# A change to a kernel

A Trainium2 kernel in Tile. Each change is traced through the code before it is run; then its result is given, and at the end why.

## The inputs

From the reference program:

~~~python
D_MODEL = 1024
BATCH = 1
SEQ = 1024
DEPTH = 1
MEM_LEN = 256
N_MIXERS = 4
GROUP_WIDTH = D_MODEL // N_MIXERS
DIL_HEADS = 4
DIL_HEAD_DIM = GROUP_WIDTH // DIL_HEADS
DIL_BRANCHES = ((128, 1), (512, 4), (2048, 16))
ATTN_BLOCK = 128
RET_HEADS = 4
RET_DK = GROUP_WIDTH // RET_HEADS
RET_DV = GROUP_WIDTH // RET_HEADS
RET_CHUNK = 128
GLA_HEADS = 4
GLA_DV = GROUP_WIDTH // GLA_HEADS
GLA_DK = GLA_DV // 2
GLA_GATE_RANK = 16
GLA_TAU = 16.0
GLA_CHUNK = 64
S5_CH = 16
S5_GROUPS = GROUP_WIDTH // S5_CH
S5_STATE = 64
S5_DT_MIN = 1e-3
S5_DT_MAX = 1e-1
MEM_HEADS = 4
MEM_HEAD_DIM = D_MODEL // MEM_HEADS
D_FF = (8 * D_MODEL + 767) // 768 * 256
DEEPNORM_ALPHA = (2 * DEPTH) ** 0.25
DEEPNORM_BETA = (8 * DEPTH) ** -0.25
LN_EPS = 1e-5
NEG_INF = -1e30
D_IN = sum(IN_SIZES)
kernel_name = 'hybrid_dilated_ret_gla_s5_block'
_first_inputs = setup_inputs
_narrow_inputs = setup_inputs
~~~

The reference program's inputs, by name, type and shape:

~~~text
x: float32 [1, 1024, 1024]
mem: float32 [1, 256, 1024]
w_in: float32 [1, 1024, 2832]
ret_gn_g: float32 [1, 256]
gla_w_gate: float32 [1, 16, 128]
gla_b_gate: float32 [1, 128]
gla_gn_g: float32 [1, 256]
s5_a_re: float32 [1, 16, 64]
s5_a_im: float32 [1, 16, 64]
s5_log_dt: float32 [1, 16]
s5_b_re: float32 [1, 16, 64, 16]
s5_b_im: float32 [1, 16, 64, 16]
s5_c_re: float32 [1, 16, 16, 64]
s5_c_im: float32 [1, 16, 16, 64]
s5_d: float32 [1, 16, 16]
s5_w_glu: float32 [1, 256, 256]
s5_b_glu: float32 [1, 256]
w_mix_out: float32 [1, 1024, 1024]
ln_mix_g: float32 [1, 1024]
ln_mix_b: float32 [1, 1024]
w_mem_q: float32 [1, 1024, 1024]
w_mem_kv: float32 [1, 1024, 2048]
w_mem_o: float32 [1, 1024, 1024]
ln_mem_g: float32 [1, 1024]
ln_mem_b: float32 [1, 1024]
w_ff_gate: float32 [1, 1024, 2816]
w_ff_up: float32 [1, 1024, 2816]
w_ff_down: float32 [1, 2816, 1024]
ln_ff_g: float32 [1, 1024]
ln_ff_b: float32 [1, 1024]
~~~

## The kernel

This version passes the check below. Parts that the changes do not touch are left out, as marked.

~~~python
import math
from contextlib import ExitStack
import numpy as np
import concourse.bass as bass
import concourse.tile as tile
from concourse import mybir
F32 = mybir.dt.float32
F32R = mybir.dt.float32r
I32 = mybir.dt.int32
U8 = mybir.dt.uint8
AF = mybir.ActivationFunctionType
ALU = mybir.AluOpType
PSUM = bass.MemoryType.PSUM
P = 128
S = 1024
NT = S // P
D = 1024
KC = D // P
DFF = 2816
NFF = DFF // P
# ... lines 21 to 60 stand in the diff
        mm(out, l[0], r[1], start=False, stop=False)
        mm(out, l[1], r[0], start=False, stop=stop)
# ... lines 63 to 71 stand in the diff
        t = self.small(s + "t", [P, n])
        nc.vector.tensor_scalar(out=y.bitcast(I32), in0=v.bitcast(I32), scalar1=1, scalar2=None,
                                op0=ALU.logical_shift_right)
        nc.vector.tensor_scalar(out=y.bitcast(I32), in0=y.bitcast(I32), scalar1=-1.0, scalar2=1597463007.0,
                                op0=ALU.mult, op1=ALU.add)
        for _ in range(3):
            nc.vector.tensor_tensor(out=t, in0=y, in1=y, op=ALU.mult)
            nc.vector.tensor_tensor(out=t, in0=t, in1=v, op=ALU.mult)
            nc.vector.tensor_scalar(out=t, in0=t, scalar1=-0.5, scalar2=1.5, op0=ALU.mult, op1=ALU.add)
            nc.vector.tensor_tensor(out=y, in0=y, in1=t, op=ALU.mult)
# ... lines 82 to 88 stand in the diff
        st = self.small("lnst", [P, 2, 6])
        for i in range(2):
            nc.vector.bn_stats(out=st[:, i, :], in_=x[:, i * 512:(i + 1) * 512])
        mv = self.small("lnmv", [P, 2])
        nc.vector.bn_aggr(out=mv, in_=st.rearrange("p a b -> p (a b)"))
        v = self.small("lnv", [P, 1])
        nc.vector.tensor_scalar(out=v, in0=mv[:, 1:2], scalar1=EPS, scalar2=None, op0=ALU.add)
        rs = self.rsqrt(v, 1, "ln")
        nc.vector.scalar_tensor_tensor(out=x, in0=x, scalar=mv[:, 0:1], in1=g, op0=ALU.subtract, op1=ALU.mult)
        nc.vector.scalar_tensor_tensor(out=x, in0=x, scalar=rs, in1=b, op0=ALU.mult, op1=ALU.add)
    def transpose_x(self, x, dst, tt):
        nc = self.nc
        c0 = (tt % 4) * P
        for q in range(2):
            ps = self.ps.tile([P, 4, P], F32, tag="tr", name=self.nm("xt"), bufs=2)
# ... lines 104 to 106 left out
            for kp in range(2):
                o = 2 * q + kp
                src = ps[:, 2 * kp:2 * kp + 2, :]
                hi = dst[0][o].rearrange("p (k t) -> p k t", k=2)[:, :, c0:c0 + P]
                lo = dst[1][o].rearrange("p (k t) -> p k t", k=2)[:, :, c0:c0 + P]
                self.split(hi, lo, src)
    def new_xT(self, s):
        return [[self.big(s, F32R) for _ in range(4)] for _ in range(2)]
    @staticmethod
    def kT(xT, k):
        return [xT[i][k // 2][:, (k % 2) * 512:(k % 2) * 512 + 512] for i in range(2)]
    def mem_kv(self):
# ... lines 119 to 126 stand in the diff
            m[1].append(lo)
        def mem(k):
            return [m[i][k // 4][:, (k % 4) * 256:(k % 4) * 256 + 256] for i in range(2)]
        self.KT = [[self.big("KT", F32R) for _ in range(2)] for _ in range(2)]
        self.V = [[self.big("V", F32R) for _ in range(2)] for _ in range(2)]
        for f in range(8):
            w = self.loadw(self.a["w_kT"][f])
            ps = self.ps.tile([P, 256], F32, tag="ps", name=self.nm("kt"))
            for k in range(KC):
                self.mm3(ps, [x[:, k * P:(k + 1) * P] for x in w], mem(k), k == 0, k == KC - 1)
            sl = slice((f % 4) * 256, (f % 4) * 256 + 256)
            self.split(self.KT[0][f // 4][:, sl], self.KT[1][f // 4][:, sl], ps)
        for cg in range(2):
            ps = [self.ps.tile([P, 512], F32, tag="ps", name=self.nm("v")) for _ in range(2)]
            for kp in range(4):
                w = self.loadw(self.a["w_v"][cg, kp])
                for kk in range(2):
                    k = 2 * kp + kk
                    for mt in range(2):
                        self.mm3(ps[mt], [x[:, mt * P:(mt + 1) * P] for x in mem(k)],
                                 [x[:, kk * 512:(kk + 1) * 512] for x in w], k == 0, k == KC - 1)
            for mt in range(2):
                sl = slice(cg * 512, (cg + 1) * 512)
                self.split(self.V[0][mt][:, sl], self.V[1][mt][:, sl], ps[mt])
    def token_major(self, wname, lhs, tts, g, b, then=None):
        nc = self.nc
        for cgs in ((0,), (1,), (2, 3)):
            w = {cg: [self.loadw(self.a[wname][cg, i]) for i in range(2)] for cg in cgs}
            for tt in tts:
                for cg in cgs:
                    ps = self.ps.tile([P, 256], F32, tag="ps", name=self.nm("tm"))
                    for k in range(KC):
                        r = [x[:, (k % 4) * 256:(k % 4) * 256 + 256] for x in w[cg][k // 4]]
                        self.mm3(ps, lhs(k, tt), r, k == 0, k == KC - 1)
                    o = self.X[tt][:, cg * 256:(cg + 1) * 256]
                    nc.vector.scalar_tensor_tensor(out=o, in0=o, scalar=ALPHA, in1=ps, op0=ALU.mult, op1=ALU.add)
                if 3 in cgs:
                    self.layer_norm(self.X[tt], g, b)
                    if then:
                        then(tt)
    def mix(self, y):
# ... lines 168 to 174 stand in the diff
            return [x[:, (tt % 4) * P:(tt % 4 + 1) * P] for x in self.kT(y[tt // 4], k)]
        def then(tt):
            if tt == 3:
                xT[0] = self.new_xT("x1T")
                for t in range(4):
                    self.transpose_x(self.X[t], xT[0], t)
        self.token_major("w_mix", lhs, range(NT), g, b, then)
        return xT
    def mem_heads(self, xT):
        nc = self.nc
        oT = [[], []]
        for h in range(4):
# ... lines 187 to 189 left out
                ps = self.ps.tile([P, 512], F32, tag="ps", name=self.nm("q"))
# ... lines 191 to 194 left out
            for tp in range(2):
                ps = self.ps.tile([P, 2, 256], F32, tag="ps", name=self.nm("s"))
                for t in range(2):
                    c0 = (2 * tp + t) * P
# ... lines 199 to 216 left out
            pT = [self.big("pT", F32R) for _ in range(2)]
            for mt in range(2):
                ps = self.ps.tile([P, 4, P], F32, tag="tr", name=self.nm("pt"), bufs=2)
# ... lines 220 to 226 left out
                ps = self.ps.tile([P, 512], F32, tag="ps", name=self.nm("pv"))
# ... lines 228 to 235 left out
    def mem_out(self, oT, hf, g, b, then=None):
# ... lines 237 to 255 left out
    def ffn(self, xT, out):
# ... lines 257 to 259 left out
        for fs in groups:
            hT = []
            for f in fs:
                acc = {}
# ... lines 264 to 266 left out
                        ps = self.ps.tile([P, 512], F32, tag="ps", name=self.nm("gu"))
# ... lines 268 to 271 left out
                hh, hl = self.big("hTh", F32R), self.big("hTl", F32R)
                for hf in range(2):
# ... lines 274 to 276 left out
                    sl = slice(hf * 512, (hf + 1) * 512)
# ... lines 278 to 280 left out
            first, last = fs is groups[0], fs is groups[-1]
            for tt in range(NT):
                for nh in range(2):
                    ps = self.ps.tile([P, 512], F32, tag="ps", name=self.nm("dn"))
                    for i in range(len(hT)):
                        self.mm3(ps, [x[:, tt * P:(tt + 1) * P] for x in hT[i]],
                                 [x[:, nh * 512:(nh + 1) * 512] for x in wd[i]], i == 0, i == len(hT) - 1)
                    o = self.X[tt][:, nh * 512:(nh + 1) * 512]
                    if first:
# ... lines 290 to 293 left out
                if last:
                    self.layer_norm(self.X[tt], g, b)
                    nc.sync.dma_start(out[tt], self.X[tt])
# ... lines 297 to 303 stand in the diff
            sl = slice(hf * 512, (hf + 1) * 512)
            self.split(self.xh[k][:, sl], self.xl[k][:, sl], raw[:, sl])
    def xm(self, k, sl):
        return [self.xh[k][:, sl], self.xl[k][:, sl]]
    def proj_first(self, ps0):
        nc = self.nc
        self.load_x()
        acc = [[ps0.tile([P, 512], F32, tag="p0", name=self.nm("p0")) for _ in range(2)] for _ in range(4)]
        for kp in range(4):
            self.load_xk(2 * kp, nc.scalar)
            w = self.loadw(self.a["w_p0"][kp])
            self.load_xk(2 * kp + 1, nc.scalar)
            for kk in range(2):
                k = 2 * kp + kk
                for f in range(4):
# ... lines 319 to 352 stand in the diff
        w = [self.loadw(self.a[name][i][:, :min(c, KC - c * i) * n], min(c, KC - c * i) * n)
             for i in range(-(-KC // c))]
        out = [self.big(s) for _ in range(2)]
        for tt in range(NT):
            ps = self.ps.tile([P, n], F32, tag="ps", name=self.nm(s))
            for k in range(KC):
                self.mm3(ps, self.xm(k, slice(tt * P, (tt + 1) * P)),
                         [x[:, (k % c) * n:(k % c + 1) * n] for x in w[k // c]], k == 0, k == KC - 1)
            self.copy(out[tt // 4][:, (tt % 4) * 256:(tt % 4 + 1) * 256], ps[:, :256])
            if n > 256:
                self.copy(self.glow[:, tt, :], ps[:, 256:])
        return [out[tt // 4][:, (tt % 4) * 256:(tt % 4 + 1) * 256] for tt in range(NT)]
    def dilated(self, f, q, k, v):
        nc = self.nc
        Z = []
        for h in range(2):
            z = self.big("Z")
            nc.sync.dma_start(z, self.a["dil_bias"][2 * f + h])
            Z.append(z)
        pb, tb = [self.big("dp") for _ in range(2)], [self.big("dpT") for _ in range(2)]
# ... lines 373 to 387 stand in the diff
                                               scale=0.125, scalar=-3e38, op0=ALU.add, op1=ALU.max, accum_out=m)
                nc.vector.tensor_scalar(out=m, in0=m, scalar1=-1.0, scalar2=None, op0=ALU.mult)
                nc.scalar.activation(out=p[:, :n], in_=p[:, :n], func=AF.Exp, bias=m, scale=1.0,
                                     accum_out=l[:, h:h + 1])
                for b0 in range(0, i + 1, 4):
                    b1 = min(i + 1, b0 + 4)
                    t = self.ps.tile([P, 4, P], F32, tag="tr", name=self.nm("dt"), bufs=2)
# ... lines 395 to 407 stand in the diff
        return y
    def silu_gate(self, g, gn):
        nc = self.nc
        for f in range(2):
            for hf in range(2):
                x = g[f][:, hf * 512:(hf + 1) * 512]
                t = self.half("gate")
# ... lines 415 to 418 left out
    def head_norm(self, o, gate, y, tt, scale=None):
# ... lines 420 to 432 left out
        if scale is not None:
            nc.vector.tensor_tensor(out=rs, in0=rs, in1=scale[0], op=ALU.mult)
        on = self.half("hn")
        for h in range(4):
            nc.vector.tensor_scalar(out=on[:, h * 64:(h + 1) * 64], in0=o[h], scalar1=mv[:, h, 0:1],
                                    scalar2=rs[:, h:h + 1], op0=ALU.subtract, op1=ALU.mult)
        t = self.ps.tile([P, 4, P], F32, tag="tr", name=self.nm("hy"), bufs=2)
        for f in range(2):
            nc.tensor.transpose(t[:, f, :], on[:, f * P:(f + 1) * P], self.ident)
            sl = slice(tt * P, (tt + 1) * P)
            nc.vector.tensor_tensor(out=y[f][:, sl], in0=t[:, f, :], in1=gate[f][:, sl], op=ALU.mult)
# ... lines 444 to 455 stand in the diff
            t = self.ps.tile([P, 4, P], F32, tag="tr", name=self.nm("rk"), bufs=2)
            for f in range(2):
                nc.tensor.transpose(t[:, f, :], k[f][:, tt * P:(tt + 1) * P], self.ident)
            o = kdt[tt // 4][:, (tt % 4) * 256:(tt % 4 + 1) * 256]
            nc.vector.tensor_tensor(out=o.rearrange("p (h d) -> p h d", h=4),
                                    in0=t[:, :2, :].rearrange("p a (b d) -> p (a b) d", b=2),
                                    in1=kd.unsqueeze(2).to_broadcast([P, 4, 64]), op=ALU.mult)
# ... lines 463 to 470 left out
        for tt in range(NT):
            sl = slice(tt * P, (tt + 1) * P)
            s = self.ps.tile([P, 2, 512], F32, tag="pd", name=self.nm("rs"), bufs=2)
# ... lines 474 to 480 left out
            o = self.ps.tile([P, 2, 512], F32, tag="pd", name=self.nm("ro"), bufs=2)
# ... lines 482 to 491 left out
    def gla(self, q, k, v, g):
        nc = self.nc
        gate = self.silu_gate(g, self.gn_gla)
        gT = self.big("glowT")
        for i in range(2):
            t = self.ps.tile([P, 4, P], F32, tag="tr", name=self.nm("gt"), bufs=2)
            for j in range(4):
                nc.tensor.transpose(t[:16, j, :], self.glow[:, 4 * i + j, :], self.ident)
            self.copy(gT[:16, i * 512:(i + 1) * 512], t[:16].rearrange("p a b -> p (a b)"))
        wg, bg = self.gla_w, self.gla_b
        la, b = self.big("la"), self.big("lb")
        for i in range(2):
            ps = self.ps.tile([P, 512], F32, tag="ps", name=self.nm("gz"))
            sl = slice(i * 512, (i + 1) * 512)
            nc.tensor.matmul(ps, wg, gT[:16, sl], start=True, stop=True)
            z = self.half("gz")
            nc.scalar.activation(out=z, in_=ps, func=AF.Abs, bias=bg, scale=1.0)
# ... lines 509 to 524 stand in the diff
                                           op0=ALU.mult, op1=ALU.mult)
# ... lines 526 to 530 left out
        dcy = self.small("gdcy", [P, 16], bufs=1)
        nc.scalar.activation(out=dcy, in_=b3[:, :, 63], func=AF.Exp, scale=1.0 / 16)
        nc.vector.tensor_tensor(out=la.rearrange("p (c n) -> p c n", n=64), in0=bl.to_broadcast([P, 16, 64]),
                                in1=b3, op=ALU.subtract)
        nc.scalar.activation(out=la, in_=la, func=AF.Exp, scale=1.0 / 16)
        nc.vector.tensor_tensor(out=kd, in0=la, in1=k, op=ALU.mult)
        kdt = self.big("gkdt")
        for i in range(2):
            t = self.ps.tile([P, 4, P], F32, tag="tr", name=self.nm("gk"), bufs=2)
            for j in range(4):
                c = (4 * i + j) * P
                nc.tensor.transpose(t[:, j, :], kd[:, c:c + P], self.ident)
# ... lines 543 to 549 stand in the diff
            u = (c % 2) * 512 + tt * 64
# ... lines 551 to 555 left out
            nc.vector.scalar_tensor_tensor(out=R[:, c * 64 + 64:c * 64 + 128], in0=R[:, c * 64:c * 64 + 64],
                                           scalar=dcy[:, c:c + 1], in1=U[:, u:u + 64],
# ... lines 558 to 564 stand in the diff
            for h in range(4):
                r = slice(64 * (h // 2), 64 * (h // 2) + 64)
                nc.tensor.matmul(s[:, h // 2, (h % 2) * P:(h % 2 + 1) * P], ke[r, sl], qi[h % 2][r, sl],
                                 start=True, stop=True)
            w = att[:, (tt % 2) * 512:(tt % 2) * 512 + 512]
            nc.vector.copy_predicated(out=w.rearrange("p (a n) -> p a n", a=2),
                                      mask=self.gla_mask.rearrange("p (a n) -> p a n", a=2), data=s[:, :, :256])
            o = self.ps.tile([P, 2, 512], F32, tag="pd", name=self.nm("go"), bufs=2)
            oh = [o[:, h // 2, (h % 2) * 64:(h % 2) * 64 + 64] for h in range(4)]
            for h in range(4):
                r = slice(64 * (h // 2), 64 * (h // 2) + 64)
                nc.tensor.matmul(oh[h], w[:, h * P:(h + 1) * P], v[tt][:, h * 64:(h + 1) * 64],
                                 start=True, stop=False)
                for e in range(2):
                    c = 2 * tt + e
                    nc.tensor.matmul(oh[h][64 * e:64 * e + 64], qi[h % 2][r, c * 64:c * 64 + 64],
                                     R[r, c * 64:c * 64 + 64], start=False, stop=True,
                                     tile_position=(64 * (h // 2), 64 * e))
            self.head_norm(oh, gate, y, tt)
        return y
# ... lines 585 to 591 stand in the diff
        v.tensor_scalar(out=k, in0=x, scalar1=1.4426950408889634, scalar2=M, op0=ALU.mult, op1=ALU.add)
        v.tensor_scalar(out=k, in0=k, scalar1=M, scalar2=None, op0=ALU.subtract)
        v.scalar_tensor_tensor(out=r, in0=k, scalar=-0.693359375, in1=x, op0=ALU.mult, op1=ALU.add)
        v.scalar_tensor_tensor(out=r, in0=k, scalar=2.12194440e-4, in1=r, op0=ALU.mult, op1=ALU.add)
# ... lines 596 to 609 stand in the diff
        v.tensor_tensor(out=ph, in0=ph, in1=sn, op=ALU.add)
        v.tensor_scalar(out=sn, in0=ph, scalar1=M, scalar2=M, op0=ALU.add, op1=ALU.subtract)
        v.tensor_tensor(out=ph, in0=ph, in1=sn, op=ALU.subtract)
        v.scalar_tensor_tensor(out=cs, in0=ph, scalar=-1.0, in1=ph, op0=ALU.mult, op1=ALU.max)
        self.nc.scalar.activation(out=sn, in_=ph, func=AF.Sin, scale=6.283185)
        self.nc.scalar.activation(out=cs, in_=cs, func=AF.Sin, scale=-6.283185, bias=self.halfpi)
# ... lines 616 to 622 stand in the diff
        dt = self.exp_precise(dt, 8, "xa")
# ... lines 624 to 626 left out
        v.tensor_scalar(out=k, in0=k, scalar1=M, scalar2=None, op0=ALU.subtract)
        c1 = 6.28125
        c2 = float(np.float32(np.round((2 * math.pi - c1) * 2 ** 20) / 2 ** 20))
        c3 = 2 * math.pi - c1 - c2
        for c in (c1, c2, c3):
            v.scalar_tensor_tensor(out=th, in0=k, scalar=-c, in1=th, op0=ALU.mult, op1=ALU.add)
        v.tensor_scalar(out=f, in0=th, scalar1=0.15915494309189535, scalar2=None, op0=ALU.mult)
        fh, fl = t("fh", 8), t("fl", 8)
# ... lines 635 to 643 left out
        ph, sn, cs = t("ph", 8, 9), t("sn", 8, 9), t("cs", 8, 9)
        bc = lambda x: x.unsqueeze(2).to_broadcast([P, 8, 9])
# ... lines 646 to 654 left out
        v.reciprocal(out=den, in_=den)
# ... lines 656 to 674 left out
        c0 = [t("c0r", 8, 32), t("c0i", 8, 32)]
# ... lines 676 to 681 left out
        self.s5 = dict(pr=pr, pi=pi, rp=rp, fh=fh, fl=fl, bb=bb, c=[cr, ci], c0=c0)
    def s5_powers(self, src, t0, j0, neg, s):
        nc, v = self.nc, self.nc.vector
        pr, pi = [self.s5[q][:, j0:j0 + 4, t0:t0 + 8].unsqueeze(3).to_broadcast([P, 4, 8, 16]) for q in ("pr", "pi")]
        xr, xi = [src[i][:, j0:j0 + 4, :].unsqueeze(2).to_broadcast([P, 4, 8, 16]) for i in range(2)]
        out = []
        for i in range(2):
# ... lines 689 to 691 left out
            v.tensor_tensor(out=a4, in0=pr, in1=(xr, xi)[i], op=ALU.mult)
# ... lines 693 to 699 stand in the diff
                if i == 0:
                    v.tensor_tensor(out=o, in0=a4[r], in1=b4[r], op=ALU.subtract)
                elif neg:
                    v.scalar_tensor_tensor(out=o, in0=a4[r], scalar=-1.0, in1=b4[r], op0=ALU.mult, op1=ALU.subtract)
                else:
                    v.tensor_tensor(out=o, in0=a4[r], in1=b4[r], op=ALU.add)
            out.append(w)
        return out
    def s5_half(self, h):
        nc, v = self.nc, self.nc.vector
        B = self.s5b
        j0 = 4 * h
        su = self.su[h]
        su3 = su.rearrange("p (s c) -> p s c", c=P)
        Dt = []
        for jj in range(4):
# ... lines 716 to 722 stand in the diff
            Dt.append(d3)
        W = self.s5_powers(self.s5["bb"], 0, j0, False, B["W"])
        Cp = self.s5_powers(self.s5["c"], 1, j0, True, B["C"])
        Vw = []
        for i in range(2):
            o = B["V"][i]
            for b in range(2):
                t = self.ps.tile([P, 4, P], F32, tag="tr", name=self.nm("sV"), bufs=2)
                for q in range(4):
                    c = (4 * b + q) * P
                    nc.tensor.transpose(t[:, q, :], W[i][:, c:c + P], self.ident)
                self.copy(o[:, b * 512:(b + 1) * 512], t.rearrange("p a b -> p (a b)"))
            Vw.append(o)
        kp = self.ps.tile([P, 4, 2, 32], F32, tag="ps", name=self.nm("sK"))
        for jj in range(4):
            for dd in range(2):
                for i in range(2):
                    c = (2 * jj + dd) * P
                    nc.tensor.matmul(kp[:, jj, dd, :], W[i][:, c:c + P], self.s5["c0"][i][:, j0 + jj, :],
# ... lines 742 to 745 left out
        ph, rot = B["t"], B["rot"]
        r3 = lambda q: q.rearrange("p (j c) -> p j c", c=P)
# ... lines 748 to 754 stand in the diff
                for dd in range(2):
# ... lines 756 to 758 left out
        z, zz = B["z"], ph
        zr, zi, ta, tb = r3(z[:, :512]), r3(z[:, 512:]), r3(zz[:, :512]), r3(zz[:, 512:])
        tt = lambda o, a, b, op: v.tensor_tensor(out=o, in0=a, in1=b, op=op)
        tt(zr, cs, vp[0], ALU.mult)
        tt(ta, sn, vp[1], ALU.mult)
# ... lines 764 to 779 left out
        lo, hi = slice(0, P - 1), slice(1, P)
# ... lines 781 to 786 left out
        X = [xr, xi]
        C4d = [q.rearrange("p (j t i) -> p j t i", j=4, t=8) for q in Cp]
        g2 = B["g"][h]
        for tq in range(2):
            yp = self.ps.tile([P, 4, P], F32, tag="ps", name=self.nm("sy"))
# ... lines 792 to 796 left out
            for t in range(4):
                for i in range(2):
                    for jj in range(4):
                        nc.tensor.matmul(yp[32 * jj:32 * jj + 32, t, :], C4d[i][:, jj, 4 * tq + t, :],
                                         X[i][:, jj, :], start=False, stop=i == 1 and t == 3, tile_position=(0, 32 * jj))
            sl = slice(tq * 512, (tq + 1) * 512)
            yv, u = self.half("s5y"), self.half("s5u")
            v.scalar_tensor_tensor(out=yv, in0=su[:, sl], scalar=self.s5d[:, h:h + 1],
# ... lines 805 to 809 left out
            v.scalar_tensor_tensor(out=g2[:, sl], in0=u, scalar=1.0, in1=yv, op0=ALU.add, op1=ALU.mult)
        return g2
    def s5_glu(self, g2):
        nc, v = self.nc, self.nc.vector
        y = [self.big("yd") for _ in range(2)]
        for f in range(2):
            gq = self.s5b["C"][f]
            v.tensor_scalar(out=gq, in0=g2[f], scalar1=0.25, scalar2=None, op0=ALU.mult)
            for tq in range(2):
                sl = slice(tq * 512, (tq + 1) * 512)
                ps = self.ps.tile([P, 512], F32, tag="ps", name=self.nm("glu"))
                for k in range(2):
                    nc.tensor.matmul(ps, self.wglu[:, k, f * P:(f + 1) * P], g2[k][:, sl], start=k == 0, stop=k == 1)
                th = self.half("s5t")
                nc.scalar.activation(out=th, in_=ps, func=AF.Tanh, bias=self.bglu[:, f:f + 1], scale=0.25)
                v.scalar_tensor_tensor(out=y[f].rearrange("p (c t) -> p t c", t=8)[:, 4 * tq:4 * tq + 4, :],
                                       in0=th.rearrange("p (t c) -> p t c", c=P), scalar=1.0,
                                       in1=gq[:, sl].rearrange("p (t c) -> p t c", c=P), op0=ALU.add, op1=ALU.mult)
# ... lines 828 to 865 stand in the diff
        rv = self.proj_v("w_rv", "rv", 256)
        rq = [self.proj_fm(6 + i, "rq") for i in range(2)]
        rg = [self.proj_fm(10 + i, "rg") for i in range(2)]
        yb = self.retention(rq, rk, rv, rg)
        return ya + yb + yc + yd
    def split_y(self, y):
        out = [self.new_xT("yT"), self.new_xT("yT")]
        for hf in range(2):
            for k in (0, 1, 4, 5, 6, 7, 2, 3):
                h, l = self.kT(out[hf], k)
                self.split(h, l, y[k][:, hf * 512:(hf + 1) * 512])
# ... lines 877 to 893 stand in the diff
    return np.concatenate([w[k * P:(k + 1) * P, c0:c0 + n] for k in ks], axis=1)
def tables():
# ... lines 896 to 901 left out
    f["dil_bias"] = np.stack(z)
# ... lines 903 to 905 left out
    order = [lg[h] for h in (0, 2, 1, 3)]
    hh = 2 * np.arange(2)[None, :] + np.arange(P)[:, None] // 64
# ... lines 908 to 916 left out
def host(i):
# ... lines 918 to 927 left out
    for nm, src in (("w_mix", "w_mix_out"), ("w_o", "w_mem_o")):
        w = np.asarray(i[src])[0]
        f[nm] = np.stack([np.stack([chunks_k(w, c * 256, 256, range(4 * h, 4 * h + 4)) for h in range(2)])
                          for c in range(4)])
    for nm, src in (("w_q", "w_mem_q"), ("w_gate", "w_ff_gate"), ("w_up", "w_ff_up")):
        w = np.asarray(i[src])[0]
        f[nm] = np.stack([chunks_k(w, t * P, P, range(KC)) for t in range(w.shape[1] // P)])
    f["w_down"] = np.asarray(i["w_ff_down"])[0].reshape(NFF, P, D)
    for nm in ("ln_mix", "ln_mem", "ln_ff"):
        for s in ("_g", "_b"):
            f[nm + s] = np.broadcast_to(np.asarray(i[nm + s])[0], (P, D))
    f["ident"] = np.eye(P, dtype=np.float32)
# ... lines 940 to 948 stand in the diff
    f["w_dv"] = np.stack([chunks_k(wdv, 0, 272, [min(k, KC - 1) for k in range(3 * h, 3 * h + 3)]) for h in range(3)])
    for n in ("gv", "rv"):
        f["w_" + n] = np.stack([chunks_k(w, o[n], 256, range(4 * h, 4 * h + 4)) for h in range(2)])
    f.update(tables())
    st = lambda q: q.reshape(8, 2, 64, -1).transpose(1, 2, 0, 3).reshape(P, -1)
    are, aim, ldt, br, bi, cr, ci = [np.asarray(i["s5_" + n])[0] for n in
                                     ("a_re", "a_im", "log_dt", "b_re", "b_im", "c_re", "c_im")]
    f["s5a"] = np.concatenate([st(are), st(aim), st(np.repeat(ldt[:, None], 64, axis=1))], axis=1)
    f["s5bc"] = np.concatenate([st(br), st(bi), st(cr.transpose(0, 2, 1)), st(ci.transpose(0, 2, 1))], axis=1)
# ... lines 958 to 974 left out
~~~

## The check

Each version is built for the chip and then run in the instruction-level simulator with its race detector on. The run must end, and the outputs must be finite and agree with the reference within bounds. A version can fail by a data race, a semaphore race, a deadlock, NaN or inf, wrong values, a read of memory that it has not written, or a refusal by the build. The simulator fills memory that was never written with NaN and refuses most reads of bytes that still belong to an earlier tile. Tile gives a tile its slot at its first write; tiles of one tag take their slots in the order in which the code first writes them, while other ready work may be reordered; a deadlock over slots is found when the kernel is built.

## Change 1, to the kernel above

~~~diff
--- before.py
+++ after.py
@@ -21,40 +21,50 @@
 ALPHA = 2.0 ** 0.25
 EPS = 1e-5
 WCH = 1024
-C4 = 35
+C4 = 37
 class Kernel:
     def __init__(self, ctx, tc, a):
         self.tc, self.nc, self.a, self.es = tc, tc.nc, a, ctx
         self.c4 = ctx.enter_context(tc.tile_pool(name="c4", bufs=C4))
-        self.wp = ctx.enter_context(tc.tile_pool(name="wp", bufs=4))
         self.cst = ctx.enter_context(tc.tile_pool(name="cst", bufs=1))
         self.sp = ctx.enter_context(tc.tile_pool(name="sp", bufs=4))
         self.n = 0
+        self.touch = None
         self.alt = 0
         self.ident = self.const("ident", [P, P])
     def nm(self, s):
         self.n += 1
         return f"{s}{self.n}"
-    def const(self, name, shape, dt=F32):
-        t = self.cst.tile(shape, dt, tag=name, name=self.nm(name))
+    def const(self, name, shape, dt=F32, pool=None):
+        t = (pool or self.cst).tile(shape, dt, tag=name, name=self.nm(name))
         self.nc.sync.dma_start(t, self.a[name])
         return t
     def big(self, s, dt=F32):
-        return self.c4.tile([P, 1024], dt, tag="c4", name=self.nm(s))
+        t = self.c4.tile([P, 1024], dt, tag="c4", name=self.nm(s))
+        i = self.nc.gpsimd.memset(t[:, 0:2].bitcast(F32), 0.0)
+        if self.touch is not None:
+            self.tc.add_manual_dep(i.ins, self.touch.ins.name, mybir.DependencyInfo(
+                mybir.DependencyClass.NoSync, mybir.DependencyReason.DATA), reason="allocation order")
+        self.touch = i
+        return t
     def half(self, s, dt=F32):
         return self.sp.tile([P, 512], dt, tag="t2", name=self.nm(s))
     def small(self, s, shape, dt=F32, bufs=4):
         return self.sp.tile(shape, dt, tag=s, name=self.nm(s), bufs=bufs)
     def split(self, hi, lo, src):
-        self.nc.scalar.copy(out=hi, in_=src)
+        self.last_split = self.nc.scalar.copy(out=hi, in_=src)
         self.nc.vector.tensor_tensor(out=lo, in0=src, in1=hi.bitcast(F32), op=ALU.subtract)
     def loadw(self, src, n=1024, eng=None):
-        raw = self.wp.tile([P, WCH], F32, tag="wraw", name=self.nm("wraw"), bufs=2)
+        raw = self.wp.tile([P, WCH], F32, tag="wraw", name=self.nm("wraw"), bufs=self.wb[0])
         (eng or self.nc.sync).dma_start(raw[:, :n], src)
-        hi = self.wp.tile([P, WCH], F32R, tag="whi", name=self.nm("whi"))
-        lo = self.wp.tile([P, WCH], F32R, tag="wlo", name=self.nm("wlo"))
+        hi = self.wp.tile([P, WCH], F32R, tag="whi", name=self.nm("whi"), bufs=self.wb[1])
+        lo = self.wp.tile([P, WCH], F32R, tag="wlo", name=self.nm("wlo"), bufs=self.wb[1])
         self.split(hi[:, :n], lo[:, :n], raw[:, :n])
         return hi[:, :n], lo[:, :n]
+    def gate(self, ins, anchor):
+        self.tc.add_manual_dep(ins.ins, anchor.ins.name, mybir.DependencyInfo(
+            mybir.DependencyClass.Sync, mybir.DependencyReason.DATA), reason="late")
+        return ins
     def mm3(self, out, l, r, start, stop):
         mm = self.nc.tensor.matmul
         mm(out, l[0], r[0], start=start, stop=False)
@@ -63,9 +73,8 @@
     def copy(self, out, in_):
         self.alt ^= 1
         if self.alt:
-            self.nc.scalar.copy(out=out, in_=in_)
-        else:
-            self.nc.vector.tensor_copy(out, in_)
+            return self.nc.scalar.copy(out=out, in_=in_)
+        return self.nc.vector.tensor_copy(out, in_)
     def rsqrt(self, v, n, s):
         nc = self.nc
         y = self.small(s + "y", [P, n])
@@ -82,7 +91,7 @@
         return y
     def bcast_row(self, name):
         t = self.big(name)
-        self.nc.sync.dma_start(t, self.a[name])
+        self.gate(self.nc.sync.dma_start(t, self.a[name]), self.last)
         return t
     def layer_norm(self, x, g, b):
         nc = self.nc
@@ -119,8 +128,8 @@
         nc = self.nc
         m = [[], []]
         for i in range(2):
-            raw = self.wp.tile([P, WCH], F32, tag="wraw", name=self.nm("wraw"), bufs=2)
-            nc.sync.dma_start(raw[:, :1024], self.a["memT"][i])
+            raw = self.wp.tile([P, WCH], F32, tag="wraw", name=self.nm("wraw"), bufs=self.wb[0])
+            self.gate(nc.sync.dma_start(raw[:, :1024], self.a["memT"][i]), self.last)
             hi, lo = self.big("memh", F32R), self.big("meml", F32R)
             self.split(hi, lo, raw[:, :1024])
             m[0].append(hi)
@@ -168,7 +177,7 @@
         nc = self.nc
         self.X = [self.big("X") for _ in range(NT)]
         for tt in range(NT):
-            nc.sync.dma_start(self.X[tt], self.a["x"][tt])
+            self.gate(nc.sync.dma_start(self.X[tt], self.a["x"][tt]), self.last)
         g, b = self.bcast_row("ln_mix_g"), self.bcast_row("ln_mix_b")
         xT = [None, None]
         def lhs(k, tt):
@@ -297,7 +306,7 @@
     def load_x(self):
         self.xh, self.xl = [None] * KC, [None] * KC
     def load_xk(self, k, eng):
-        raw = self.wp.tile([P, WCH], F32, tag="wraw", name=self.nm("xraw"), bufs=2)
+        raw = self.wp.tile([P, WCH], F32, tag="wraw", name=self.nm("xraw"), bufs=self.wb[0])
         eng.dma_start(raw[:, :1024], self.a["xT"][k])
         self.xh[k], self.xl[k] = self.big("xh", F32R), self.big("xl", F32R)
         for hf in range(2):
@@ -319,34 +328,60 @@
                     for hf in range(2):
                         self.mm3(acc[f][hf], [x[:, kk * 512 + f * P:kk * 512 + (f + 1) * P] for x in w],
                                  self.xm(k, slice(hf * 512, (hf + 1) * 512)), k == 0, k == KC - 1)
-        self.su, self.dq = [], []
+        self.su, g = [], []
         for f in range(2):
             t = self.big("su")
             for hf in range(2):
                 o = t.rearrange("p (s c) -> p s c", c=P)[:, :, hf * 64:(hf + 1) * 64]
-                self.copy(o, acc[f][hf].rearrange("p (c s) -> p s c", s=8))
+                self.s5_anchor = self.copy(o, acc[f][hf].rearrange("p (c s) -> p s c", s=8))
             self.su.append(t)
-        for f in range(2):
-            self.dq.append(self.split_new("dq", acc[2 + f]))
-    def split_new(self, s, acc):
-        t = [self.big(s, F32R) for _ in range(2)]
+        for f in (2, 3):
+            t = self.big("gqk")
+            for hf in range(2):
+                self.copy(t[:, hf * 512:(hf + 1) * 512], acc[f][hf])
+            g.append(t)
+        return g
+    def stack(self, s, acc):
+        nc = self.nc
+        res = []
+        for h in range(2):
+            r, o = slice(64 * h, 64 * h + 64), slice(64 - 64 * h, 128 - 64 * h)
+            a = self.big(s + "h", F32R)
+            b = self.big(s + "l", F32R) if s == "k" else a
+            for hf in range(2):
+                sl = slice(hf * 512, (hf + 1) * 512)
+                src, hi = acc[hf][r], a[r, sl].bitcast(F32)
+                nc.scalar.copy(out=a[r, sl], in_=src)
+                if s == "k":
+                    nc.scalar.copy(out=a[o, sl], in_=src)
+                    nc.vector.tensor_tensor(out=b[r, sl], in0=src, in1=hi, op=ALU.subtract)
+                nc.vector.tensor_tensor(out=b[o, sl], in0=src, in1=hi, op=ALU.subtract)
+            res.append((a, b))
+        return res
+    def fm(self, i, evac):
+        w = self.loadw(self.a["w_fm"][i])
+        acc = []
         for hf in range(2):
-            sl = slice(hf * 512, (hf + 1) * 512)
-            self.split(t[0][:, sl], t[1][:, sl], acc[hf])
-        return t
-    def proj_fm(self, i, s, split=False):
-        w = self.loadw(self.a["w_fm"][i])
-        t = [self.big(s, F32R) for _ in range(2)] if split else self.big(s)
-        for hf in range(2):
-            ps = self.ps.tile([P, 512], F32, tag="ps", name=self.nm(s))
+            ps = self.ps.tile([P, 512], F32, tag="ps", name=self.nm("fm"))
             for k in range(KC):
                 self.mm3(ps, [x[:, k * P:(k + 1) * P] for x in w], self.xm(k, slice(hf * 512, (hf + 1) * 512)),
                          k == 0, k == KC - 1)
-            sl = slice(hf * 512, (hf + 1) * 512)
-            if split:
-                self.split(t[0][:, sl], t[1][:, sl], ps)
-            else:
-                self.copy(t[:, sl], ps)
+            acc.append(ps)
+            if evac:
+                evac(hf, ps)
+        return acc
+    def proj_fm(self, i, s):
+        t = self.big(s)
+        def evac(hf, ps):
+            self.last = self.copy(t[:, hf * 512:(hf + 1) * 512], ps)
+        self.fm(i, evac)
+        return t
+    def proj_su(self, i):
+        t = self.big("su")
+        def evac(hf, ps):
+            o = t.rearrange("p (s c) -> p s c", c=P)[:, :, hf * 64:(hf + 1) * 64]
+            self.last = self.copy(o, ps.rearrange("p (c s) -> p s c", s=8))
+        self.fm(i, evac)
         return t
     def proj_v(self, name, s, n):
         c = 4 if n == 256 else 3
@@ -373,15 +408,16 @@
         y = self.big("ya")
         for i in range(NT):
             n = (i + 1) * P
-            o = self.ps.tile([P, 2, 64], F32, tag="ps", name=self.nm("do"))
             l = self.small("dl", [P, 2])
+            on = self.small("don", [P, P], bufs=2)
             for h in range(2):
                 hh = 2 * f + h
-                r = slice(64 * h, 64 * h + 64)
                 s = self.ps.tile([P, 1024], F32, tag="pd", name=self.nm("ds"), bufs=2)
                 for c0 in range(0, n, 512):
                     c1 = min(n, c0 + 512)
-                    self.mm3(s[:, c0:c1], [x[r, i * P:(i + 1) * P] for x in q], [x[r, c0:c1] for x in k], True, True)
+                    for j in range(2):
+                        nc.tensor.matmul(s[:, c0:c1], q[h][0][:, i * P:(i + 1) * P], k[h][j][:, c0:c1],
+                                         start=j == 0, stop=j == 1)
                 p, pT = pb[h], tb[h]
                 m = self.small("dm", [P, 1])
                 nc.vector.tensor_tensor_reduce(out=p[:, :n], in0=s[:, :n], in1=Z[h][:, 1024 - n:],
@@ -395,13 +431,13 @@
                     for b in range(b0, b1):
                         nc.tensor.transpose(t[:, b - b0, :], p[:, b * P:(b + 1) * P], self.ident)
                     self.copy(pT[:, b0 * P:b1 * P], t[:, :b1 - b0, :].rearrange("p a b -> p (a b)"))
+                o = self.ps.tile([P, 64], F32, tag="tr", name=self.nm("do"), bufs=2)
                 for b in range(i + 1):
-                    nc.tensor.matmul(o[:, h, :], pT[:, b * P:(b + 1) * P], v[b][:, hh * 64:(hh + 1) * 64],
+                    nc.tensor.matmul(o, pT[:, b * P:(b + 1) * P], v[b][:, hh * 64:(hh + 1) * 64],
                                      start=b == 0, stop=b == i)
-            nc.vector.reciprocal(out=l, in_=l)
-            on = self.small("don", [P, P], bufs=2)
-            nc.vector.tensor_tensor(out=on.rearrange("p (h e) -> p h e", h=2), in0=o,
-                                    in1=l.unsqueeze(2).to_broadcast([P, 2, 64]), op=ALU.mult)
+                nc.vector.reciprocal(out=l[:, h:h + 1], in_=l[:, h:h + 1])
+                nc.vector.tensor_scalar(out=on[:, h * 64:(h + 1) * 64], in0=o, scalar1=l[:, h:h + 1], scalar2=None,
+                                        op0=ALU.mult)
             t = self.ps.tile([P, 4, P], F32, tag="tr", name=self.nm("dy"), bufs=2)
             nc.tensor.transpose(t[:, 0, :], on, self.ident)
             self.copy(y[:, i * P:(i + 1) * P], t[:, 0, :])
@@ -444,12 +480,12 @@
     def retention(self, q, k, v, g):
         nc = self.nc
         dec = self.big("rdec")
-        nc.sync.dma_start(dec[:, :526], self.a["ret_dec"])
+        self.gate(nc.sync.dma_start(dec[:, :526], self.a["ret_dec"]), self.last)
         kd, g128, sc = dec[:, 512:516], dec[:, 516:518], (dec[:, 518:522], dec[:, 522:526])
         gate = self.silu_gate(g, self.gn_ret)
         U = self.ps.tile([P, 1024], F32, tag="pd", name=self.nm("rU"), bufs=2)
         R = self.big("R")
-        nc.gpsimd.memset(R[:, :128], 0.0)
+        self.gate(nc.gpsimd.memset(R[:, :128], 0.0), self.last)
         y = [self.big("yb") for _ in range(2)]
         kdt = [self.big("kdt") for _ in range(2)]
         for tt in range(NT - 1):
@@ -509,16 +545,16 @@
             nc.scalar.activation(out=z, in_=z, func=AF.Exp, scale=-1.0)
             nc.scalar.activation(out=z, in_=z, func=AF.Ln, bias=1.0, scale=1.0)
             nc.vector.tensor_scalar(out=la[:, sl], in0=ps, scalar1=bg, scalar2=0.0, op0=ALU.add, op1=ALU.min)
-            nc.vector.tensor_tensor(out=la[:, sl], in0=la[:, sl], in1=z, op=ALU.subtract)
+            anchor = nc.vector.tensor_tensor(out=la[:, sl], in0=la[:, sl], in1=z, op=ALU.subtract)
         rst = self.big("grst")
-        nc.gpsimd.memset(rst, 1.0)
+        self.gate(nc.gpsimd.memset(rst, 1.0), anchor)
         nc.gpsimd.memset(rst.rearrange("p (c n) -> p c n", n=64)[:, :, 0:1], 0.0)
         nc.vector.tensor_tensor_scan(out=b, data0=rst, data1=la, initial=0.0, op0=ALU.mult, op1=ALU.add)
         eb = rst
         qi, ke, kd = [self.big("qi") for _ in range(2)], None, la
         nc.scalar.activation(out=eb, in_=b, func=AF.Exp, scale=1.0 / 16)
         for i in range(2):
-            nc.gpsimd.memset(qi[i], 0.0)
+            self.gate(nc.gpsimd.memset(qi[i], 0.0), anchor)
         for h in range(4):
             r = slice(32 * h, 32 * h + 32)
             nc.vector.scalar_tensor_tensor(out=qi[h % 2][r], in0=q[r], scalar=32.0 ** -0.5, in1=eb[r],
@@ -543,7 +579,7 @@
             self.copy(kdt[:, i * 512:(i + 1) * 512], t.rearrange("p a b -> p (a b)"))
         U = self.ps.tile([P, 1024], F32, tag="pd", name=self.nm("gU"), bufs=2)
         R = self.big("gR")
-        nc.gpsimd.memset(R[:, :64], 0.0)
+        self.gate(nc.gpsimd.memset(R[:, :64], 0.0), anchor)
         for c in range(15):
             r = slice(64 * (c % 2), 64 * (c % 2) + 64)
             tt = c // 2
@@ -558,7 +594,7 @@
                                            op0=ALU.mult, op1=ALU.add)
         y = [self.big("yc") for _ in range(2)]
         att = self.big("gatt")
-        nc.gpsimd.memset(att, 0.0)
+        self.gate(nc.gpsimd.memset(att, 0.0), anchor)
         for tt in range(NT):
             sl = slice(tt * P, (tt + 1) * P)
             s = self.ps.tile([P, 2, 512], F32, tag="pd", name=self.nm("gs"), bufs=2)
@@ -585,7 +621,7 @@
     def exp_precise(self, x, n, s):
         nc = self.nc
         v = nc.vector
-        t = lambda q: self.small(s + q, [P, n], bufs=1)
+        t = lambda q: self.cf.tile([P, n], F32, tag=s + q, name=self.nm(s))
         k, r, p = t("k"), t("r"), t("p")
         M = 12582912.0
         v.tensor_scalar(out=x, in0=x, scalar1=-100.0, scalar2=88.72283, op0=ALU.max, op1=ALU.min)
@@ -596,14 +632,16 @@
         v.tensor_scalar(out=p, in0=r, scalar1=1.0 / 5040, scalar2=None, op0=ALU.mult)
         for c in (1.0 / 720, 1.0 / 120, 1.0 / 24, 1.0 / 6, 0.5, 1.0):
             v.scalar_tensor_tensor(out=p, in0=p, scalar=c, in1=r, op0=ALU.add, op1=ALU.mult)
-        e = self.small(s + "e", [P, n], I32, bufs=1)
+        e = self.cf.tile([P, n], I32, tag=s + "e", name=self.nm("s5e"))
         v.tensor_scalar(out=k, in0=k, scalar1=-127.0, scalar2=127.0, op0=ALU.max, op1=ALU.min)
         v.tensor_scalar(out=e, in0=k, scalar1=127.0, scalar2=8388608.0, op0=ALU.add, op1=ALU.mult)
         v.scalar_tensor_tensor(out=p, in0=p, scalar=1.0, in1=e.bitcast(F32), op0=ALU.add, op1=ALU.mult)
         return p
-    def sincos(self, ph, m, fh, fl, sn, cs):
+    def sincos(self, ph, m, fh, fl, sn, cs, anchor=None):
         v, M = self.nc.vector, 12582912.0
-        v.tensor_tensor(out=ph, in0=fh, in1=m, op=ALU.mult)
+        ins = v.tensor_tensor(out=ph, in0=fh, in1=m, op=ALU.mult)
+        if anchor is not None:
+            self.gate(ins, anchor)
         v.tensor_scalar(out=sn, in0=ph, scalar1=M, scalar2=M, op0=ALU.add, op1=ALU.subtract)
         v.tensor_tensor(out=ph, in0=ph, in1=sn, op=ALU.subtract)
         v.tensor_tensor(out=sn, in0=fl, in1=m, op=ALU.mult)
@@ -616,7 +654,7 @@
     def s5_setup(self):
         nc = self.nc
         v = nc.vector
-        t = lambda q, *sh: self.small("s5" + q, [P] + list(sh), bufs=1)
+        t = lambda q, *sh: self.cf.tile([P] + list(sh), F32, tag="s5" + q, name=self.nm("s5"))
         are, aim, dt = self.s5a[:, 0:8], self.s5a[:, 8:16], t("dt", 8)
         M = 12582912.0
         v.tensor_copy(dt, self.s5a[:, 16:24])
@@ -693,7 +731,7 @@
             v.tensor_tensor(out=b4, in0=pi, in1=(xi, xr)[i], op=ALU.mult)
             w4 = w.rearrange("p (j t i) -> p j t i", j=4, t=8)
             for g in range(2):
-                nc.gpsimd.memset(w4[64 * g:64 * g + 64, :, :, 16 - 16 * g:32 - 16 * g], 0.0)
+                self.gate(nc.gpsimd.memset(w4[64 * g:64 * g + 64, :, :, 16 - 16 * g:32 - 16 * g], 0.0), self.s5_anchor)
             for g in range(2):
                 r = slice(64 * g, 64 * g + 64)
                 o = w4[r, :, :, 16 * g:16 * g + 16]
@@ -716,7 +754,7 @@
             d = B["D"][jj]
             d3 = d.rearrange("p (s c) -> p s c", c=P)
             for dl in range(1, 4):
-                nc.gpsimd.memset(d3[32 * dl:32 * dl + 32, 0:dl, :], 0.0)
+                self.gate(nc.gpsimd.memset(d3[32 * dl:32 * dl + 32, 0:dl, :], 0.0), self.s5_anchor)
             for dl in range(4):
                 (nc.sync if dl % 2 else nc.scalar).dma_start(
                     d3[32 * dl:32 * dl + 32, dl:, :], su3[32 * jj:32 * jj + 32, 0:8 - dl, :])
@@ -748,7 +786,7 @@
         sn, cs = r3(rot[:, :512]), r3(rot[:, 512:])
         bc = lambda q: self.s5[q][:, j0:j0 + 4].unsqueeze(2).to_broadcast([P, 4, P])
         m8 = self.s5m[:, :P].unsqueeze(1).to_broadcast([P, 4, P])
-        self.sincos(r3(ph[:, :512]), m8, bc("fh"), bc("fl"), sn, cs)
+        self.sincos(r3(ph[:, :512]), m8, bc("fh"), bc("fl"), sn, cs, self.s5_anchor)
         vp = [self.ps.tile([P, 4, P], F32, tag="ps", name=self.nm("sv")) for _ in range(2)]
         for i in range(2):
             for jj in range(4):
@@ -828,38 +866,39 @@
         return y
     def consts(self):
         nc = self.nc
-        self.s5a = self.const("s5a", [P, 24])
-        self.s5m = self.const("s5m", [P, P + 9])
-        self.s5bc = self.const("s5bc", [P, 512])
-        self.sml = self.const("smallv", [P, 9])
+        self.s5a = self.const("s5a", [P, 24], pool=self.cf)
+        self.s5m = self.const("s5m", [P, P + 9], pool=self.cf)
+        self.s5bc = self.const("s5bc", [P, 512], pool=self.cf)
+        self.sml = self.const("smallv", [P, 9], pool=self.cf)
         s = self.sml
         self.s5d, self.gn_ret, self.gn_gla, self.gla_b = s[:, 0:2], s[:, 4:6], s[:, 6:8], s[:, 8:9]
         self.bglu = self.small("bglu", [P, 2], bufs=1)
         nc.vector.tensor_scalar(out=self.bglu, in0=s[:, 2:4], scalar1=0.5, scalar2=None, op0=ALU.mult)
-        self.wglu = self.const("w_glu", [P, 2, 256])
-        self.gla_w = self.const("gla_w", [16, P])
+        self.wglu = self.const("w_glu", [P, 2, 256], pool=self.cf)
+        self.gla_w = self.const("gla_w", [16, P], pool=self.cf)
         m = self.half("gm")
         nc.sync.dma_start(m, self.a["gla_mask"])
-        self.gla_mask = self.cst.tile([P, 512], U8, tag="gmask", name="gmask")
+        self.gla_mask = self.cf.tile([P, 512], U8, tag="gmask", name="gmask")
         nc.vector.tensor_copy(self.gla_mask, m)
         self.halfpi = self.small("halfpi", [P, 1], bufs=1)
         nc.vector.memset(self.halfpi, math.pi / 2)
-        self.glow = self.cst.tile([P, NT, 16], F32, tag="glow", name="glow")
-    def front(self):
+        self.glow = self.cf.tile([P, NT, 16], F32, tag="glow", name="glow")
+    def front(self, gq, gk):
         self.consts()
         self.s5_setup()
-        self.s5b = {n: [self.big("s5" + n) for _ in range(c)] for n, c in
-                    (("D", 4), ("W", 2), ("C", 2), ("V", 2), ("g", 2))}
+        self.s5b = {n: [self.big("s5" + n) for _ in range(c)] for n, c in (("D", 4), ("W", 2), ("C", 2))}
         for n in ("t", "rot", "z"):
             self.s5b[n] = self.big("s5" + n)
+        for n in ("V", "g"):
+            self.s5b[n] = [self.big("s5" + n) for _ in range(2)]
+        dv = self.proj_v("w_dv", "dv", 272)
         g2 = [self.s5_half(h) for h in range(2)]
         yd = self.s5_glu(g2)
-        dv = self.proj_v("w_dv", "dv", 272)
-        ya = [self.dilated(0, self.dq[0], self.dq[1], dv)]
-        q, k = self.proj_fm(0, "dq", True), self.proj_fm(1, "dk", True)
+        q, k = [self.stack(n, self.fm(i, None)) for i, n in enumerate("qk")]
+        ya = [self.dilated(0, q, k, dv)]
+        gv = self.proj_v("w_gv", "gv", 256)
+        q, k = [self.stack(n, self.fm(2 + i, None)) for i, n in enumerate("qk")]
         ya.append(self.dilated(1, q, k, dv))
-        gq, gk = self.proj_fm(2, "gq"), self.proj_fm(3, "gk")
-        gv = self.proj_v("w_gv", "gv", 256)
         gog = [self.proj_fm(4 + i, "gog") for i in range(2)]
         yc = self.gla(gq, gk, gv, gog)
         rk = [self.proj_fm(8 + i, "rk") for i in range(2)]
@@ -877,17 +916,25 @@
         return out
     def pool(self, ctx, **tags):
         return ctx.enter_context(self.tc.tile_pool(name=self.nm("ps"), bufs=tags["bufs"], space=PSUM))
+    def psum(self, ctx, bufs):
+        return ctx.enter_context(self.tc.tile_pool(name=self.nm("ps"), bufs=bufs, space=PSUM))
+    def sbuf(self, ctx, bufs):
+        return ctx.enter_context(self.tc.tile_pool(name=self.nm("sb"), bufs=bufs))
     def run(self, out, only_front=False):
         with ExitStack() as c:
-            self.proj_first(self.pool(c, bufs=8))
+            self.wp, self.wb = self.sbuf(c, 1), (2, 3)
+            self.cf = self.sbuf(c, 1)
+            with ExitStack() as c1:
+                first = self.proj_first(self.psum(c1, 8))
+            with ExitStack() as c1:
+                self.ps = self.psum(c1, 2)
+                y = self.front(*first)
+                if only_front:
+                    return y
+                self.mem_kv()
         with ExitStack() as c:
-            self.ps = self.pool(c, bufs=2)
-            y = self.front()
-            if only_front:
-                return y
-            self.mem_kv()
-        with ExitStack() as c:
-            self.ps = self.pool(c, bufs=6)
+            self.wp, self.wb = self.sbuf(c, 1), (3, 4)
+            self.ps = self.psum(c, 6)
             x2T = self.memory(self.mix(self.split_y(y)))
             self.ffn(x2T, out)
 def chunks_k(w, c0, n, ks):
@@ -940,9 +987,10 @@
     w = np.asarray(i["w_in"])[0]
     o = dict(dq=0, dk=256, dv=512, rq=768, rk=1024, rv=1280, rg=1536, gq=1792, gk=1920, gv=2048, glow=2304,
              gog=2320, su=2576)
-    w0 = np.concatenate([w[:, o["su"]:o["su"] + 256], w[:, o["dq"]:o["dq"] + P], w[:, o["dk"]:o["dk"] + P]], axis=1)
+    o["su0"], o["su1"] = o["su"], o["su"] + P
+    w0 = np.concatenate([w[:, o[n]:o[n] + P] for n in ("su0", "su1", "gq", "gk")], axis=1)
     f["w_p0"] = np.stack([chunks_k(w0, 0, 512, (2 * p, 2 * p + 1)) for p in range(4)])
-    cols = [o["dq"] + P, o["dk"] + P] + [o[n] + t * P for n, c in (("gq", 1), ("gk", 1), ("gog", 2), ("rq", 2),
+    cols = [o["dq"], o["dk"], o["dq"] + P, o["dk"] + P] + [o[n] + t * P for n, c in (("gog", 2), ("rq", 2),
                                                                    ("rk", 2), ("rg", 2)) for t in range(c)]
     f["w_fm"] = np.stack([chunks_k(w, c, P, range(KC)) for c in cols])
     wdv = np.concatenate([w[:, o["dv"]:o["dv"] + 256], w[:, o["glow"]:o["glow"] + 16]], axis=1)
~~~

### Trace

1. The hunks, in order.
- `C4` 35→37; `wp` leaves `__init__`; `const` takes a pool; `big` gains a GpSimd `memset` of columns 0:2, chained by a NoSync edge; `loadw` uses `self.wb`; `gate` adds a Sync edge.
- `copy` returns its instruction.
- `bcast_row`, the `memT` load and the `X` loads are gated on `self.last`; `load_xk` uses `wb[0]`.
- `proj_first` returns gq, gk; new `stack`, `fm`, `proj_su`; `proj_fm` sets `self.last`.
- `dilated`: two K=128 score matmuls; `o` moves from tag "ps" to "tr"; normalisation per head.
- `retention`, `gla`, `s5_powers`, `s5_half`, `sincos`: DMAs and memsets gated on `self.last`, `anchor`, `self.s5_anchor`.
- `exp_precise`, `s5_setup`, `consts`: tiles move to pool `cf`.
- `front`: reordered. `run`: scoped `wp`, `cf`, PSUM pools. Host: `w_p0`, `w_fm` columns.

2. Do the host columns match the indices? `w0` = su0, su1, gq, gk, so `acc[0..1]` feed `su` and `acc[2..3]` feed `g`, unpacked as `front(gq, gk)`. `cols` = dq, dk, dq+P, dk+P (0–3), gog 4–5, rq 6–7, rk 8–9, rg 10–11. `fm(0..1)` and `fm(2+i)` take 0–3; `proj_fm(4+i)`, `(8+i)`, `(6+i)`, `(10+i)` keep their columns. The indices agree.

3. Is the stacked product right? For h=0, r=0:64, o=64:128. For q, `b = a`: `a[r]`=q_hi, `b[o]`=q−q_hi=q_lo. For k: `a[r]`=`a[o]`=k_hi, `b[r]`=`b[o]`=k_lo. j=0 gives q_hi·k_hi+q_lo·k_hi, j=1 gives q_hi·k_lo+q_lo·k_lo; the sum is q·k. For h=1 the halves swap on both operands alike. All 128 partitions × 1024 columns are written over hf=0,1. `src` lies in PSUM and `hi` in SBUF, both starting at 64h, so no instruction has two SBUF inputs in different quadrants, and one PSUM input only. The outputs at `o` start at the other half; start partitions are 0 or 64. The Trainium skill does not say whether ScalarE may shift start partitions; that stays open.

4. PSUM in the front pool. "ps" 2 banks, "tr" 2 banks, "pd" 2×2 banks: 8. `fm(i, None)` holds both "ps" slots until `stack` reads them; `stack` runs before the next `fm`. In `dilated`, i=0: `t` (dt) slot, then `o`, then h=1 `t`, `o`, then dy. `t` is released after its `self.copy` into `pT`, `o` after the `tensor_scalar`; at most two are needed at i=7 (two dt tiles in turn, then `o`). The score group for c0=512 sits in the second bank of `s` with its own `start=j == 0`. `l[:, h:h+1]` is written by `accum_out` before the reciprocal, and `on` is fully written by h=0,1. No fault here.

5. Are the gate names set in time? `self.s5_anchor` is set in `proj_first`, before `s5_half`. `self.last` is first set by `proj_fm(4, ...)`; its first printed use is in `retention`, later. `anchor` comes from the `la` loop. Every anchor precedes its gated instruction in code order, so each edge points backwards.

6. What does the touch do to slots? Each `big` tile's first write is now its memset, and `add_manual_dep(i.ins, self.touch.ins.name, ...)` chains them. A c4 tile therefore takes its slot at the `big()` call, and a blocked touch blocks all later ones. A deadlock follows if, at some `big()` call, 37 earlier tiles still have accessors depending on it. The count follows.

7. Front, first part. xh/xl 16, su 2, gqk 2 = 20. s5b: D4, W2, C2, t, rot, z, V2, g2 = 15, giving 35. `dv` out 2 = 37. `s5_glu` allocates yd0, yd1 as tiles 38 and 39. They need two releases that do not depend on yd: D, W, V, t, rot, z and su are last used in `s5_half`, which the printed lines run without `big`. Its gated memsets depend on `s5_anchor`, earlier touches and, in the second `s5_half`, the first one's accesses to the same tiles. Whether GpSimd's queue places those memsets ahead of the blocked touch rests on the scheduler; other ready work may be reordered, so the printed code shows no cycle. Lines 689–691 (source of `w`, `a4`, `b4`) are left out.

8. Front, later peaks. After S5: x 16, gqk 2, dv 2, yd 2 = 22. `stack` q 2, k 4 = 28; `dilated` Z2, dp2, dpT2, ya = 35. Second round: 23 + gv 2 = 25, +6 = 31, +7 = 38 would exceed 37. Recount: x16, gqk2, dv2, yd2, ya0 1, gv2 = 25; q2, k4 = 31; Z2 = 33; dp2 = 35; dpT2 = 37; `y = self.big("ya")` is tile 38.

9. Can tile 38 get a slot? A release must come from the 37 live ones without needing `y`. x tiles are read by `proj_fm(4+i)` onward, whose outputs are later `big` tiles behind this touch in the chain; they cannot finish. gqk, gv wait for `gla`; yd, ya0 wait for `split_y`. That leaves q, k, Z, dp, dpT, dv, released after the last i=7 access in `dilated(1)`. Can the loop reach i=7 without `y`? The i=0 tail is `transpose(t[:, 0, :], on, ...)` then `self.copy(y[:, 0:P], t[:, 0, :])`. The copy needs `y`, so dy(0) keeps one "tr" slot. i=1 proceeds on the other slot: dt, release, `o`, release, dt, `o`, then dy(1) takes it and also waits on `y`. At i=2 the first dt tile finds both `bufs=2` slots of "tr" held. The scores for i=2 can run, but `pb[h]` must be transposed before i=3 overwrites it, so q, k, Z, dp, dpT, dv never reach their last access. No c4 tile is released.

10. Is the count of 38 firm? `dv` returns views of two `big` tiles, used by both `dilated` calls. `gv = self.proj_v("w_gv", ...)` now stands before the second `stack`, and its readers in `gla` need `gog`, later touches. The s5b tiles, su and the first round's q, k, Z, dp, dpT are freed and excluded. `gm` is a "t2" tile, outside c4. `pb, tb` are 2+2. `y` has dtype F32 from `big`, in c4. The total 16+2+2+2+1+2+6+2+4+1 = 38 stands against `C4 = 37`. xh/xl all stay live, since each later `fm` reads `xm(k)` for k=0..7 into a "ps" tile whose evacuation needs a blocked tile: gog0's two accumulators fill both "ps" slots and wait on `t`.

11. Remaining places. SBUF: c4 148 KiB; front `wp` (2+3+3)×4 = 32 KiB; back (3+4+4)×4 = 44 KiB with `cf` closed. The `sp` tags are partly left out, so the total cannot be formed. With `wb[1]=3`, `proj_v("w_dv")` loads three chunks, all live together: 3 slots suffice. `token_major` `(2, 3)` needs 4 and has 4. The touch writes F32 zeros through a bitcast into F32R tiles; those columns are overwritten before matmul reads them, and the builder's view of it is not printed.

12. Weighing. Arithmetic, indices and PSUM budget close. Open items are the partition-shifting copies, the bitcast memset and SBUF space, each only possible. The slot shortage at `big("ya")` in `dilated(1)` follows from printed lines on every schedule: 38 tiles against 37 slots, closed into a cycle through the "tr" slots. The expected result is a deadlock found at build.

Verdict before the run: it deadlocks (chance of passing: 6 in 100).

### Result

The version deadlocked.

~~~text
DeadlockException: Deadlock detected!
Tile ya339_2281 (needed by I-2282, InstMemset from kernel.py::44) is waiting for a slot of tag 'c4' of pool 'c4' (bufs=37); all of that tag's slots are held by Z333_2267, Z334_2270, dp335_2273, dp336_2275, dpT337_2277, dpT338_2279, dv118_579, dv119_581, gqk51_387, gqk52_391, gv307_1907, gv308_1909, kh329_2243, kh331_2255, kl330_2245, kl332_2257, qh322_2175, qh323_2181, xh14_85, xh20_101, xh23_159, xh29_175, xh32_233, xh38_249, xh41_307, xh47_323, xl15_87, xl21_103, xl24_161, xl30_177, xl33_235, xl39_251, xl42_309, xl48_325, ya204_1485, yd172_1293, yd173_1295.
Tile ds386_2441 (needed by I-2442, InstMatmult from kernel.py::419) is waiting for a slot of tag 'pd' of pool 'ps53' (bufs=2); all of that tag's slots are held by ds375_2396, ds379_2416.
Tile dt366_2362 (needed by I-2363, InstMatmult from kernel.py::432) is waiting for a slot of tag 'tr' of pool 'ps53' (bufs=2); all of that tag's slots are held by dy350_2313, dy361_2350.
Tile fm446_2759 (needed by I-2760, InstMatmult from kernel.py::70) is waiting for a slot of tag 'ps' of pool 'ps53' (bufs=2); all of that tag's slots are held by fm440_2699, fm441_2725.
Tile whi558_3562 (needed by I-3564, InstTensorCopy from kernel.py::55) is waiting for a slot of tag 'whi' of pool 'sb2' (bufs=3); all of that tag's slots are held by whi444_2755, whi547_3444, whi553_3504.
Tile wraw574_3786 (needed by I-3787, InstDMACopy from kernel.py::59) is waiting for a slot of tag 'wraw' of pool 'sb2' (bufs=2); all of that tag's slots are held by wraw557_3560, wraw560_3566.
If the tiles on a line above must be live at the same time, raise bufs= for their tag or give some of them another tag.
  line 1019, in kernel: with tile.TileContext(nc) as tc, ExitStack() as ctx:
~~~

## Trying a fix

Steps 8 to 10 found this: `ya339` finds all 37 'c4' slots held, `gv307` and `gv308` among them, while `dy350` and `dy361` hold 'tr'. Moving `gv` behind `dilated(1)` removes two early tiles; raising `C4` would cost 4 KiB per partition.

~~~diff
--- before.py
+++ after.py
@@ -897,7 +897,7 @@
         q, k = [self.stack(n, self.fm(i, None)) for i, n in enumerate("qk")]
         ya = [self.dilated(0, q, k, dv)]
-        gv = self.proj_v("w_gv", "gv", 256)
         q, k = [self.stack(n, self.fm(2 + i, None)) for i, n in enumerate("qk")]
         ya.append(self.dilated(1, q, k, dv))
+        gv = self.proj_v("w_gv", "gv", 256)
         gog = [self.proj_fm(4 + i, "gog") for i in range(2)]
         yc = self.gla(gq, gk, gv, gog)
~~~

The second `ya` becomes tile 36 of 37, so its copies run, the "tr" slots come free and `dilated(1)` can release its tiles to `gv` and `gog`. The printed `gla` tiles reach 37 only if `glowT` and `la` stayed live, and both are released on the way; retention reaches 36. No space is added. A fault behind the deadlock, in the shifted copies of `stack`, could still show. Chance of passing: 72 in 100.

The patched version passed the check.

The run confirms that two fewer early tiles suffice in the check; the patched version was not run on a chip. It cures the shortage and keeps the touches and `C4 = 37`, but gives up projecting `gv` between the two `dilated` calls. The forecast's totals for `gla` and `retention` assume that their left-out lines make no c4 tile, a guess; the run shows only that no deadlock follows there.

## Why change 1 failed

Tile gives a tile its slot at its first write and takes it back after its last access; a tag whose holders all wait on the next tile cannot move. The touch makes that first write the memset in `big`. Before the change `gv`, `gq` and `gk` were projected after `dilated(1)` and q and k took 4 tiles, so its `ya` was tile 16+2+2+1+4+7 = 32 against `C4 = 35`.

On a chip. The build stops while the instructions are being ordered, so no program exists and nothing reaches a chip.

The trace in hindsight. The forecast was right, and steps 8 to 10 decided it. Step 1 is wrong in one detail that decides nothing: what `sincos` gates is its first `tensor_tensor`, neither a DMA nor a memset. Step 10's remark on both "ps" slots fits the message, whose two holders there are likely the accumulators of the first `gog` projection. Step 7 rested on left-out lines and on the scheduler; the message settles it, since both yd tiles hold slots. The patched version leaves the partition-shifting `nc.scalar.copy`, the bitcast memset, `C4` and both `wb` settings as they were, so its pass settles the doubts of steps 3, 11 and 12 for the build and the simulator.

To carry over. When a change reorders phases or adds tiles in a shared tag, count the live tiles at each first write against `bufs`. At a peak above `bufs`, check whether any holder can be released without the new tile, including through small tags such as "tr" whose evacuation writes that tile.
